# A change to a kernel

A Trainium2 kernel in Tile. Each change is traced through the code before it is run; then its result is given, and at the end why.

## The inputs

From the reference program:

~~~python
D_MODEL = 1024
BATCH = 1
SEQ = 512
DEPTH = 1
D_MIX = D_MODEL
HEAD_SIZE = 64
RWKV_DIM = D_MIX // 2
RWKV_HEADS = RWKV_DIM // HEAD_SIZE
POOL_DIM = D_MIX - RWKV_DIM
POOL_WINDOWS = (2, 4, 8, 16)
POOL_GROUPS = len(POOL_WINDOWS)
POOL_GROUP_DIM = POOL_DIM // POOL_GROUPS
DECAY_LORA = max(32, int(round(1.8 * D_MODEL ** 0.5 / 32)) * 32)
AAA_LORA = max(32, int(round(1.8 * D_MODEL ** 0.5 / 32)) * 32)
GATE_LORA = max(32, int(round(0.6 * D_MODEL ** 0.8 / 32)) * 32)
N_DIR = 2
RWKV_IN = 3 * RWKV_DIM + N_DIR * DECAY_LORA + N_DIR * AAA_LORA + GATE_LORA
D_IN = RWKV_IN + POOL_DIM
RWKV_SPLITS = (RWKV_DIM, 2 * RWKV_DIM, 3 * RWKV_DIM,
               3 * RWKV_DIM + N_DIR * DECAY_LORA,
               3 * RWKV_DIM + N_DIR * DECAY_LORA + N_DIR * AAA_LORA)
GN_EPS = 64e-5
RMS_EPS = 1e-5
N_KEYS = 128
N_EXPERTS = N_KEYS * N_KEYS
PEER_HEADS = 8
PEER_TOPK = 16
PEER_QDIM = 256
PEER_KHALF = PEER_QDIM // 2
PEER_BLOCK = 128
CHUNK = 64
N_PREV_CHUNKS = 8
def setup_inputs(seed=0):
    out = dict(first_inputs(seed))
    for name, value in second_inputs(seed + 1).items():
        if name != "x":
            out[name + "_2"] = value
    return out
def setup_inputs(seed=0):
    import zlib
    import numpy as np
    out = dict(_drawn_inputs(seed))
    spreads = {}
    factors = {'k_k': 3.299,
     'ln_x_w': 3.224,
     'ln_x_b': 3.119,
     'n1_g_2': 5.155,
     'n2_g_2': 5.327,
     'rel_bias_2': 4.732,
     'n3_g_2': 7.283,
     'nf_g_2': 2.781}
    for name, (base, spread) in spreads.items():
        noise = np.random.default_rng([zlib.crc32(name.encode()), seed]).standard_normal(out[name].shape)
        drawn = base * np.exp(spread * noise) if base else spread * noise
        out[name] = __import__('jax').numpy.asarray(drawn.astype(out[name].dtype))
    for name, factor in factors.items():
        out[name] = (out[name] * factor).astype(out[name].dtype)
    return out
~~~

## The kernel

This version passes the check below. Parts that the changes do not touch are left out, as marked.

~~~python
import math
from contextlib import ExitStack
import concourse.bass as bass
import concourse.tile as tile
from concourse import mybir
from concourse._compat import with_exitstack
F32 = mybir.dt.float32
F32R = mybir.dt.float32r
I32 = mybir.dt.int32
U32 = mybir.dt.uint32
AF = mybir.ActivationFunctionType
ALU = mybir.AluOpType
AX = mybir.AxisListType
PSUM = bass.MemoryType.PSUM
T = 512
D = 1024
KD = 8
# ... lines 18 to 20 left out
VEC = [
    ("norm1_w", 8), ("norm2_w", 8), ("norm_f_w", 8), ("n1_g_2", 8), ("n2_g_2", 8), ("n3_g_2", 8),
    ("nf_g_2", 8), ("mu0", 16), ("mu1", 16), ("w0", 8), ("a0", 8), ("k_k", 4), ("k_a", 4),
# ... lines 24 to 32 left out
NCST = 1090
# ... lines 34 to 39 left out
def tile_two_blocks(ctx: ExitStack, tc: tile.TileContext, a: dict, out: bass.AP, dbg=None):
    nc = tc.nc
    V, S, G, PE = nc.vector, nc.scalar, nc.gpsimd, nc.tensor
    if dbg and "wrap" in dbg:
        V, S, G, PE = (dbg["wrap"](e) for e in (V, S, G, PE))
    def mk(c, name, bufs, space=None, side=None):
        kw = dict(space=space) if space is not None else {}
# ... lines 47 to 53 stand in the diff
    V.memset(ones, 1.0)
    def vv(name, j):
        o = VOFF[name] + j
        return vec[:, o:o + 1]
    def tap(name, ap):
        if dbg and name in dbg:
            nc.sync.dma_start(dbg[name], ap)
    def split_r(hi, lo, src, eng):
        S.activation(hi, src, AF.Copy)
        eng.tensor_sub(lo, src, hi)
    nb = mk(ctx, "nb", 2)
    def scaled_split(hi, lo, x, g, eng=None):
        S.activation(hi, x, AF.Copy, scale=g)
        (eng or V).scalar_tensor_tensor(lo, x, g, hi, op0=ALU.mult, op1=ALU.subtract)
    def add_squares(acc, pool, tag, x, k, scale=1.0, bufs=None, eng=None):
        if k == 0:
            S.activation(acc, x, AF.Square, scale=scale)
            return
        sq = pool.tile([128, D if bufs else T], F32, tag=tag, name="sq", bufs=bufs)[:, :T]
        S.activation(sq, x, AF.Square, scale=scale)
        (eng or V).tensor_add(acc, acc, sq)
    def total(ps, acc):
        for t in range(4):
            PE.matmul(ps[:, t:t + 1], acc[:, t * 128:(t + 1) * 128], ones[:, 0:1], start=True, stop=True)
        return ps
    def inv_rms(ps, eps, mean=1.0 / D):
        ms = nb.tile([128, 4], F32, tag="ms", name="ms")
        V.tensor_scalar(ms, ps[:, :4], mean, eps, op0=ALU.mult, op1=ALU.add)
        S.activation(ms, ms, AF.Sqrt)
        rs = nb.tile([128, 4], F32, tag="rs", name="rs", bufs=3)
        V.reciprocal(rs, ms)
        return rs
    def spread(ps, rs, pool):
        for t in range(4):
            PE.matmul(ps[:, t * 128:(t + 1) * 128], rs[:, t:t + 1].to_broadcast([128, 128]), ident,
                      start=True, stop=True)
        rb = pool.tile([128, T], F32, tag="rb", name="rb")
        S.activation(rb, ps, AF.Copy)
        return rb
    class Lin:
        def __init__(self, pool, w, kd, loeng=None, bufs=3, rbufs=None, part=KD, k0=0):
            self.pool, self.w, self.kd, self.loeng, self.bufs = pool, w, kd, loeng or G, bufs
# ... lines 96 to 103 stand in the diff
                lo = self.pool.tile([128, self.part, 128], F32R, tag="wlo", name="wlo", bufs=self.bufs)
                split_r(hi[:, :n], lo[:, :n], raw[:, :n], self.loeng)
                self.ready[f, p] = (hi, lo)
        def mm(self, ps, f, xh, xl, m=128):
            if (f, 0) not in self.ready:
                self.load(f)
            n, last = 0, 3 * self.kd - 1
            for p, (k0, nk) in enumerate(self.parts):
                hi, lo = self.ready.pop((f, p))
                for w_, x_ in ((hi, xl), (lo, xh), (hi, xh)):
                    for k in range(nk):
                        PE.matmul(ps, w_[:, k, :m], x_[:, k0 + k, :], start=n == 0, stop=n == last)
                        n += 1
        def mm_rows(self, tiles, xh, xl):
            for _, f in tiles:
                if (f, 0) not in self.ready:
                    self.load(f)
            for p, (k0, nk) in enumerate(self.parts):
                got = [self.ready.pop((f, p)) for _, f in tiles]
                for k in range(nk):
                    for (ps, _), (hi, lo) in zip(tiles, got):
                        for n, (w_, x_) in enumerate(((hi, xl), (lo, xh), (hi, xh))):
                            PE.matmul(ps, w_[:, k, :], x_[:, k0 + k, :], start=k0 + k + n == 0,
                                      stop=k0 + k == self.kd - 1 and n == 2)
    dram = ctx.enter_context(tc.tile_pool(name="dram", bufs=1, space=bass.MemoryType.DRAM))
    xdram = a["xT"].rearrange("(k p) t -> p k t", p=128)
    x1_d = dram.tile([128, KD, T], F32, name="x1_d")
    cx1 = ctx.enter_context(ExitStack())
    with ExitStack() as c1:
        pooled_d = dram.tile([4, 128, T], F32, name="pooled_d")
        gate_d = dram.tile([4, 128, T], F32, name="gate_d")
        ppb = mk(c1, "ppb", 2, PSUM)
        ppf = mk(c1, "ppf", 2, PSUM)
        ppi = mk(c1, "ppi", 1, PSUM)
        ppz = mk(c1, "ppz", 1, PSUM)
        ppw = mk(c1, "ppw", 2, PSUM)
        lw = mk(c1, "lw", 1)
# ... lines 141 to 147 stand in the diff
        mu = lw.tile([128, 16], F32, name="mu")
        V.tensor_add(mu, vec[:, VOFF["mu0"]:VOFF["mu0"] + 16], vec[:, VOFF["mu1"]:VOFF["mu1"] + 16])
        V.tensor_scalar(mu, mu, -1.0, 1.0, op0=ALU.mult, op1=ALU.add)
        oma = lw.tile([128, 4], F32, name="oma")
        V.tensor_scalar(oma, vec[:, VOFF["k_a"]:VOFF["k_a"] + 4], -1.0, 1.0, op0=ALU.mult, op1=ALU.add)
        nkk_ = lw.tile([128, 4], F32, name="nkk_")
        V.tensor_scalar(nkk_, vec[:, VOFF["k_k"]:VOFF["k_k"] + 4], -1.0, None, op0=ALU.mult)
        cw = c1.enter_context(ExitStack())
        hp_ = mk(cw, "hp", 1, side="right")
        wp = mk(cw, "wp", 1, side="right")
        tw = mk(cw, "tw", 1, side="right")
        hi = hp_.tile([128, KD, T], F32R, name="hi")
        lo = hp_.tile([128, KD, T], F32R, name="lo")
        pad = hp_.tile([128, T + 2], F32, name="pad")
# ... lines 162 to 179 stand in the diff
            V.scalar_tensor_tensor(dst, pad[:m, 0:T], vv("mu0", f)[:m], dst, op0=ALU.mult, op1=ALU.add)
            V.scalar_tensor_tensor(dst, pad[:m, 2:T + 2], vv("mu1", f)[:m], dst, op0=ALU.mult, op1=ALU.add)
        sig = [tw.tile([m, T], F32, name=f"sig{m}") for m in (128, 32)]
        def gate():
            for i in range(4):
# ... lines 185 to 187 left out
                pg = psb(ppw)
# ... lines 189 to 191 left out
                S.activation(gt, pg, AF.Copy)
                nc.sync.dma_start(gate_d[i], gt)
        def pooling(g, ps):
            p = tw.tile([128, T + 32], F32, tag="pool0", name="pool0")
            G.memset(p[:, 0:16], 0.0)
            G.memset(p[:, T + 16:T + 32], 0.0)
# ... lines 198 to 211 left out
            nc.sync.dma_start(pw, a["pool_w"][g])
            ps2 = psb(ppw)
            PE.matmul(ps2, pw, m_, start=True, stop=True)
            pl = tw.tile([128, T], F32, tag="sh", name="pl", bufs=2)
            S.activation(pl, ps2, AF.Copy, scale=vv("pool_scale", g))
# ... lines 217 to 229 stand in the diff
                    t = rkv[n, i] = lw.tile([128, T], F32, tag=n, name=n, bufs=2 if n == "v" else 1)
                    shifted(ps, f, t)
                else:
                    t = tw.tile([128, T], F32, tag="sh", name="sh", bufs=2)
                    shifted(ps, f, t)
# ... lines 235 to 250 left out
        yb = mk(c1, "yb", 3)
        tp = mk(c1, "tp2", 1)
        sbd = mk(c1, "sbd", 1)
# ... lines 254 to 256 left out
        for t in zb:
            G.memset(t, 0.0)
        slots = [None, None]
        def open_slots(n, side):
            c = c1.enter_context(ExitStack())
            p = mk(c, f"slot{n}", 1, side=side)
            gb = [p.tile([128, 8, 128], F32, name=f"gb{n}{d}") for d in range(2)]
            for t in gb:
                G.memset(t, 0.0)
# ... lines 266 to 270 left out
        mlow = cst[:, C_ML:C_ML + 64]
        mx = cst[:, C_MX:C_MX + 128]
        def head_scale(pp, sq, eps):
            ps = psb(pp)
            for t in range(4):
                PE.matmul(ps[:, t * 2:t * 2 + 2], sq[:, t * 128:(t + 1) * 128], cst[:, C_IND:C_IND + 2],
                          start=True, stop=True)
            rs = tp.tile([128, 2, 8], F32, tag=f"rs{eps is None}", name="rs", bufs=2)
            if eps is None:
                S.activation(rs[:, 0], ps[:, :8], AF.Sqrt)
                V.tensor_scalar(rs[:, 0], rs[:, 0], 1e-12, None, op0=ALU.max)
            else:
                V.tensor_scalar(rs[:, 0], ps[:, :8], 1.0 / 64, eps, op0=ALU.mult, op1=ALU.add)
                S.activation(rs[:, 0], rs[:, 0], AF.Sqrt)
            V.reciprocal(rs[:, 1], rs[:, 0])
            pb = psb(pp)
            for t in range(4):
                for j in range(2):
                    PE.matmul(pb[j * 64:j * 64 + 64, t * 128:(t + 1) * 128],
                              rs[:, 1, t * 2 + j:t * 2 + j + 1].to_broadcast([128, 64]), ident,
                              start=True, stop=True)
            return pb
        def front(i):
            pool, gb, _ = slots[i % 2]
            qd = Q[i] = {}
            if i:
                for q, n in enumerate("rkv"):
# ... lines 298 to 305 left out
            G.tensor_scalar(rbo, bones, vv("r_k", i), None, op0=ALU.mult)
            sq = tp.tile([128, T], F32, tag="e2", name="sq")
            S.activation(sq, kT, AF.Square, scale=vv("k_k", i))
            nkk = tp.tile([128, T], F32, tag="nkk", name="nkk")
            pk_ = head_scale(ppf, sq, None)
            V.scalar_tensor_tensor(nkk, kT, nkk_[:, i:i + 1], pk_, op0=ALU.mult, op1=ALU.mult)
            sga = []
            for d in range(2):
                for n, (tag, b) in enumerate((("sg", "w0"), ("at", "a0"))):
                    pz = psb(ppf)
                    PE.matmul(pz, wup[:, d * 2 + n, :], lora[:, n, :], start=True, stop=True)
                    t = tp.tile([128, T], F32, tag=tag, name=tag, bufs=2)
                    S.activation(t, flip(pz) if d else pz, AF.Sigmoid, bias=vv(b, d * 4 + i))
# ... lines 319 to 321 left out
            for d in range(2):
# ... lines 323 to 327 left out
                V.tensor_tensor_scan(cs, cst[:, C_RSF:C_RSF + T], sg, 0.0, op0=ALU.mult, op1=ALU.add)
                en = tp.tile([128, T], F32, tag="e3", name="en")
                S.activation(en, cs, AF.Exp, scale=LAM)
                ex = tp.tile([128, 8, 65], F32, tag="e4", name="e4")
                G.memset(ex[:, :, 0:1], 1.0)
                S.activation(ex[:, :, 1:65], c8(cs), AF.Exp, scale=-LAM)
# ... lines 334 to 338 left out
                G.tensor_mul(rd[:, :, 64:128], ident2[:, None, :].to_broadcast([128, 8, 64]),
# ... lines 340 to 342 left out
                V.scalar_tensor_tensor(bt, fl(nkk), -1.0, at, op0=ALU.mult, op1=ALU.mult)
                V.tensor_mul(kb[:, :, 64:128], c8(bt), c8(en))
                V.tensor_scalar(at, at, vv("k_a", i), oma[:, i:i + 1], op0=ALU.mult, op1=ALU.add)
                V.tensor_mul(at, at, fl(kT))
                V.tensor_mul(kb[:, :, 0:64], c8(at), c8(en))
                for n, z in enumerate((zk, zb_)):
                    for js, t in halves(z):
                        S.activation(t, kb[js, :, n * 64:n * 64 + 64], AF.Copy)
                r_ = tp.tile([128, T], F32, tag="sg", name="r_", bufs=2)
                G.tensor_mul(r_, at, fl(rT))
# ... lines 353 to 357 left out
                for h in range(2):
                    cs_ = slice(h * 4, h * 4 + 4)
                    p = psb(ppf).rearrange("p (c t) -> p c t", t=128)
                    for c in range(4):
                        PE.matmul(p[:, c, :], za[:, h * 4 + c, :], kb[:, h * 4 + c, :], start=True, stop=True)
                    for js, t in halves(g_[:, cs_]):
                        V.tensor_tensor(t, p[js, :, 0:64], mlow[js, None, :].to_broadcast([64, 4, 64]), op=ALU.mult)
                    V.tensor_tensor(lc[:, d, cs_], p[:, :, 64:128], mlow[:, None, :].to_broadcast([128, 4, 64]),
                                    op=ALU.mult)
# ... lines 367 to 380 left out
        def invert(i):
# ... lines 382 to 415 left out
            G.memset(th, 0.0)
# ... lines 417 to 421 left out
            pp = psb(ppi)
# ... lines 423 to 428 left out
            pt = psb(ppi)
            for m in range(16):
                for q in range(4):
                    PE.matmul(pt[qsl[q], m * 32:m * 32 + 32], p1[qsl[q], m, :], dn[qsl[q], m, :],
                              start=True, stop=True, tile_position=(q * 32, q * 32))
            for q in range(4):
                S.activation(block(q, q % 2 * 32), m3(pt)[qsl[q]].rearrange("p (d c) s -> p d c s", d=2), AF.Copy)
            tn = inv.tile([128, 2, 16, 32], F32, tag="tr", name="tn")
            pn = psb(ppi)
# ... lines 438 to 441 left out
            for q in (1, 3):
                S.activation(tn[qsl[q], 0], m3(pn)[qsl[q]], AF.Copy)
            pp = psb(ppi)
# ... lines 445 to 448 left out
            for q in (0, 2):
                S.activation(tn[qsl[q], 1], m3(pp)[qsl[q]], AF.Copy)
            pp = psb(ppi)
# ... lines 452 to 456 left out
            for q in (1, 3):
                S.activation(block(q, 0), m3(pp)[qsl[q]].rearrange("p (d c) s -> p d c s", d=2), AF.Copy)
        def solve(i):
# ... lines 460 to 462 left out
            for d in range(2):
                u = qd[d]
                rd, x_, kc, at_, g_ = u["rd"], u["x"], u["kc"], u["at"], u["g"]
                for h in range(2):
                    cs_ = slice(h * 4, h * 4 + 4)
                    p = psb().rearrange("p (c t) -> p c t", t=128)
                    for c in range(4):
                        PE.matmul(p[:, c, :], th[:, h * 4 + c, d, :], x_[:, h * 4 + c, :], start=True, stop=True)
                    S.activation(x_[:, cs_], p, AF.Copy)
                for h in range(2):
                    cs_ = slice(h * 4, h * 4 + 4)
                    p = psb().rearrange("p (c t) -> p c t", t=128)
# ... lines 475 to 479 left out
                    p = psb().rearrange("p (c t) -> p c t", t=128)
# ... lines 481 to 488 left out
                for js, t in halves(z):
                    G.tensor_copy(t, c8(flip(vT) if d else vT)[js])
                for h in range(2):
                    cs_ = slice(h * 4, h * 4 + 4)
                    p = psb().rearrange("p (c t) -> p c t", t=128)
                    for c in range(4):
                        PE.transpose(p[:, c, :], z[:, h * 4 + c, :], ident)
                    S.activation(x_[:, cs_], p, AF.Copy)
                for h in range(2):
                    n = 4 - h
                    p = psb().rearrange("p (c t) -> p c t", t=128)
                    for c in range(n):
                        PE.matmul(p[:, c, :], g_[:, h * 4 + c, :], x_[:, h * 4 + c, :], start=True, stop=True)
                    if h == 0:
                        S.activation(th[:, 1, d, :], p[:, 0, :], AF.Copy)
                    S.activation(g_[:, h * 4 + 1 - h:h * 4 + n], p[:, 1 - h:n], AF.Copy)
        def chain(i):
            qd = Q[i]
            th = qd["th"]
            po = qd["po"] = psb()
# ... lines 509 to 526 left out
        def back(i):
# ... lines 528 to 532 left out
            S.activation(o, po, AF.Copy)
            pb = psb()
            PE.matmul(pb, cst[:, C_CEN:C_CEN + 128], o, start=True, stop=True)
            S.activation(o, pb, AF.Copy)
            sq = tp.tile([128, T], F32, tag="gn", name="sq")
            S.activation(sq, pb, AF.Square)
            pb = head_scale(ppb, sq, 64e-5)
            V.tensor_mul(o, o, pb)
            V.tensor_scalar(o, o, vv("ln_x_w", i), vv("ln_x_b", i), op0=ALU.mult, op1=ALU.add)
            V.tensor_add(o, o, qd["bon"])
            V.tensor_mul(o, o, gt)
        lcp = mk(c1, "lcp", 2)
        def inv_lc():
            return lcp.tile([128, 2, 8, 64], F32, tag="lc", name="lc")
        eyeb = cst[:, C_E32:C_E32 + 32]
# ... lines 548 to 563 stand in the diff
        xt = xp.tile([128, KD, T], F32, name="xt")
        for k in range(0, KD, 2):
            nc.sync.dma_start(xt[:, k:k + 2, :], xdram[:, k:k + 2, :])
        open_slots(1, "right")
        for i in range(1, 3):
            front(i)
# ... lines 570 to 574 left out
        wp = mk(c1, "wp3", 1)
        def split2(k, src, xh, xl, eng):
            split_r(xh[:, k, :], xl[:, k, :], src, eng)
        def project(k0, n, xh, xl, done=False):
            lin = Lin(wp, a["w_out"], n, bufs=3, part=4, k0=k0)
            for f in range(KD):
                ps = psb(ppw)
                lin.mm(ps, f, xh, xl)
                V.tensor_add(xt[:, f, :], xt[:, f, :], ps)
                if done:
                    scaled_split(hu[:, f, :], lu[:, f, :], xt[:, f, :], vv("norm2_w", f))
                    add_squares(done, wp, "pd", xt[:, f, :], f)
# ... lines 587 to 589 left out
        for k in range(4):
            t = wp.tile([128, T], F32, tag="pd", name="pd")
            nc.sync.dma_start(t, pooled_d[k])
            split2(k, t, ph, pl, G)
# ... lines 594 to 600 left out
        for k in range(4):
            split2(k, yt[k], ph, pl, V if k == 3 else G)
# ... lines 603 to 605 left out
        xu = mk(cx1, "xu", 1, side="right")
        hu = xu.tile([128, KD, T], F32R, name="hu")
        lu = xu.tile([128, KD, T], F32R, name="lu")
        sums = wp.tile([128, T], F32, name="sums")
        project(3, 1, ph[:, 3:], pl[:, 3:], done=sums)
        rb2 = spread(psb(ppi), inv_rms(total(psb(ppi), sums), 1e-5), xu)
        nc.sync.dma_start(x1_d, xt)
        tap("x1", xt)
# ... lines 614 to 617 left out
    hi = hb.tile([128, KD, T], F32R, name="hi")
    lo = hb.tile([128, KD, T], F32R, name="lo")
# ... lines 620 to 622 left out
    with ExitStack() as c1:
        pk = mk(c1, "pk", 1)
        pss = mk(c1, "pss", 2, PSUM)
        htok = pk.tile([128, D], F32, name="htok")
        acc = pk.tile([128, D], F32, name="acc")
# ... lines 628 to 631 left out
        G.memset(acc, 0.0)
# ... lines 633 to 635 left out
        def u_load(b):
            raw = wb.tile([128, KD, 128], F32, tag="wraw", name="uraw", bufs=3)
            nc.sync.dma_start(raw, a["peer_ut"][b])
            uh = wb.tile([128, KD, 128], F32R, tag="whi", name="uh")
            ul = wb.tile([128, KD, 128], F32R, tag="wlo", name="ul")
            split_r(uh, ul, raw, G)
            uld[b] = (uh, ul)
        def s_block(b):
# ... lines 644 to 650 left out
            for w_, x_ in ((uh, lo), (ul, hi), (uh, hi)):
                for k in range(KD):
# ... lines 653 to 664 left out
        def gather_dma(s, pool):
# ... lines 666 to 669 left out
            G.indirect_dma_start(out=r, out_offset=None, in_=tab,
                                 in_offset=bass.IndirectOffsetOnAxis(ap=idx[:, i:i + 1], axis=0))
        def gather(s):
            r = rows.pop(s)
            if s < 128:
                V.scalar_tensor_tensor(r, r, 1.0, htok, op0=ALU.mult, op1=ALU.mult, accum_out=act[:, s:s + 1])
# ... lines 676 to 678 left out
            else:
                V.scalar_tensor_tensor(acc, r, coef[:, s - 128:s - 127], acc, op0=ALU.mult, op1=ALU.add)
        with ExitStack() as c2:
            hp_ = mk(c2, "hp4", 1)
            pps = mk(c2, "pps4", 2, PSUM)
            ppt = mk(c2, "ppt4", 2, PSUM)
            ppg = mk(c2, "ppg4", 2, PSUM)
# ... lines 686 to 688 left out
            G.iota(io, pattern=[[1, 128]], base=0, channel_multiplier=0, allow_small_or_imprecise_dtypes=True)
# ... lines 690 to 699 left out
            with ExitStack() as c3:
                tp = mk(c3, "tp4q", 2)
                np_ = mk(c3, "np4", 3)
                lin = blin(a["wq"], KD)
                for f in range(2):
                    lin.load(f)
                def normed(k):
                    h = np_.tile([128, T], F32, tag="h", name="h")
                    V.scalar_tensor_tensor(h, xt[:, k, :], vv("norm2_w", k), rb2, op0=ALU.mult, op1=ALU.mult)
                    split_r(hi[:, k, :], lo[:, k, :], h, G)
# ... lines 710 to 718 stand in the diff
                    V.tensor_mul(q, ps, rb2)
                    ps = ppt.tile([128, 512], F32, tag="pt", name="ps")
                    for t in range(4):
                        PE.matmul(ps[:, t * 128:(t + 1) * 128], q[:, t * 128:(t + 1) * 128], keys[:, f, :],
                                  start=True, stop=True)
                    s_ = tp.tile([128, 4, 128], F32, tag="s", name="s", bufs=2)
                    S.activation(s_.rearrange("p t n -> p (t n)"), ps, AF.Copy)
                    for t in range(4):
                        top16(vals[:, t, f // 2, f % 2], ids[:, t, f // 2, f % 2], s_[:, t, :])
                    if f < KD:
                        normed(f)
            cx1.close()
            tp = mk(c2, "tp4", 2)
            def route(t):
# ... lines 733 to 758 left out
                V.tensor_scalar(late, abf[:, 0], 1.0, 8.0, op0=ALU.is_equal, op1=ALU.mult)
                V.tensor_add(ij[:, 1], ij[:, 1], late)
                e12 = tp.tile([128, 2, 8, 16], F32, tag="e12", name="e12", bufs=1)
                for p in range(2):
                    for hh in range(2):
# ... lines 764 to 767 left out
                        G.tensor_mul(oh, oh, idf[:, hs_, p, None, :].to_broadcast([128, 4, 16, 16]))
# ... lines 769 to 772 left out
                sm = tp.tile([128, 2, 8], F32, tag="sm", name="sm", bufs=1)
                V.tensor_reduce(sm[:, 0], gt, axis=AX.X, op=ALU.add)
                V.reciprocal(sm[:, 1], sm[:, 0])
                rb_ = sm[:, 1, :, None].to_broadcast([128, 8, 16])
                if t == NT_:
                    V.tensor_mul(gw.rearrange("p (h s) -> p h s", s=16), gt, rb_)
                    e_ = e12.rearrange("p q h s -> p q (h s)")
                    V.scalar_tensor_tensor(idx, e_[:, 0], 128.0, e_[:, 1], op0=ALU.mult, op1=ALU.add)
                    return None
                V.tensor_mul(gt, gt, rb_)
                pt = ppt.tile([128, 512], F32, tag="pt", name="pt")
                for n, src in enumerate((e12[:, 0], e12[:, 1], gt)):
                    PE.transpose(pt[:, n * 128:(n + 1) * 128], src.rearrange("p h s -> p (h s)"), ident)
                tr = tp.tile([128, 3, 128], F32, tag="gtr", name="gtr", bufs=2)
                S.activation(tr.rearrange("p a t -> p (a t)"), pt[:, :384], AF.Copy)
# ... lines 788 to 794 left out
            def gates(t, tr):
                for hf in range(128 // TS):
                    stg = tp.tile([128, 128, TS], F32, tag="stg", name="stg", bufs=2)
                    for q in range(TS // 4):
# ... lines 799 to 803 left out
                        for i in range(4):
                            V.tensor_scalar(o1[:, i, :], io, tr[:, 0, t0 + i:t0 + i + 1], tr[:, 2, t0 + i:t0 + i + 1],
                                            op0=ALU.is_equal, op1=ALU.mult)
# ... lines 807 to 809 left out
                        S.activation(stg[:, :, q * 4:q * 4 + 4], pg.rearrange("p t i -> p i t"), AF.Copy)
# ... lines 811 to 817 left out
        nx = mk(ctx, "nx", 2, side="right")
        xbig = mk(ctx, "xbig", 1, side="right")
        xt = xbig.tile([128, KD, T], F32, name="xt")
        nc.sync.dma_start(xt, x1_d)
        with ExitStack() as c2:
            vp_ = mk(c2, "vpool", 2)
            gp = mk(c2, "gp", 2)
            psv = mk(c2, "psv", 1, PSUM)
# ... lines 826 to 836 left out
            def v_hi(b):
                vh = vp_.tile([128, D], F32R, tag="vh", name="vh")
                S.activation(vh, vld[b], AF.Copy)
# ... lines 840 to 854 left out
            by_hand = c2.enter_context(ExitStack())
# ... lines 856 to 873 left out
            for b in range(128):
# ... lines 875 to 892 left out
                for t in range(NT_):
                    ts_ = slice(t * 128, (t + 1) * 128)
                    for q, (l_, r_) in enumerate(((gl, vh), (gh, vl), (gh, vh))):
# ... lines 896 to 900 left out
            for n in range(6):
                t = tok[n // 2][:, (n % 2) * 512:(n % 2) * 512 + 512]
                (S.activation(t, pv[n], AF.Copy) if n % 2 else V.tensor_copy(t, pv[n]))
            gc = gp.tile([128, KD], F32, name="gc", bufs=1)
            of, og = VOFF["norm_f_w"], VOFF["n1_g_2"]
            V.tensor_mul(gc, vec[:, of:of + KD], vec[:, og:og + KD])
            acc1 = gp.tile([128, D], F32, tag="row", name="acc1", bufs=8)[:, :T]
            acc2 = gp.tile([128, D], F32, tag="row", name="acc2", bufs=8)[:, :T]
            for k in range(KD):
                pt = pss.tile([128, 512], F32, tag="pss", name="pt")
                for t in range(4):
                    src = tok[t] if t < NT_ else acc
                    PE.transpose(pt[:, t * 128:(t + 1) * 128], src[:, k * 128:(k + 1) * 128], ident)
                V.tensor_add(xt[:, k, :], xt[:, k, :], pt)
                scaled_split(hi[:, k, :], lo[:, k, :], xt[:, k, :], gc[:, k:k + 1])
                add_squares(acc1, gp, "row", xt[:, k, :], k, bufs=8)
                add_squares(acc2, gp, "row", xt[:, k, :], k, vv("norm_f_w", k), bufs=8, eng=G)
            r1 = inv_rms(total(pss.tile([128, 512], F32, tag="pss", name="pn"), acc1), 1e-5)
            r2 = gp.tile([128, 4], F32, name="r2", bufs=1)
            V.tensor_mul(r2, r1, r1)
            V.tensor_mul(r2, r2, total(pss.tile([128, 512], F32, tag="pss", name="pn"), acc2)[:, :4])
            r2 = inv_rms(r2, 1e-6)
            V.tensor_mul(r2, r2, r1)
            rbf = spread(pss.tile([128, 512], F32, tag="pss", name="pn"), r1, nx)
            rb = spread(pss.tile([128, 512], F32, tag="pss", name="pn"), r2, nx)
    tap("x2", xt)
    def normed_f():
        for k in range(KD):
            V.scalar_tensor_tensor(xt[:, k, :], xt[:, k, :], vv("norm_f_w", k), rbf, op0=ALU.mult, op1=ALU.mult)
        tap("x3", xt)
    def follow(ppn, sqp, gname):
        acc = sqp.tile([128, T], F32, tag="acc", name="acc", bufs=1)
        def feed(k):
            if gname:
                scaled_split(hi[:, k, :], lo[:, k, :], xt[:, k, :], vv(gname, k))
            add_squares(acc, sqp, "sq", xt[:, k, :], k)
            if k == KD - 1:
                ps = total(ppn.tile([128, 512], F32, tag="ps", name="ps"), acc)
                feed.rs = inv_rms(ps, 1e-6)
                feed.rb = spread(ppn.tile([128, 512], F32, tag="ps", name="ps"), feed.rs, nx)
        return feed
    def ffn(wi, wo, rb, gname, first=None):
        with ExitStack() as c2:
            hp_ = mk(c2, "hpf", 1)
            tp = mk(c2, "tpf", 2)
            ppn = mk(c2, "ppnf", 2, PSUM)
            pps = mk(c2, "ppsf", 6, PSUM)
            dh = hp_.tile([128, 22, T], F32R, name="dh")
            dl = hp_.tile([128, 22, T], F32R, name="dl")
            lin = blin(wi, KD)
            lout = blin(wo, 22)
            order = [n * 22 + f for f in range(22) for n in range(2)]
            for n in range(3):
                lin.load(order[n])
            first_ps = [pps.tile([128, 512], F32, tag="ps", name="ps") for n in range(3)]
            lin.mm_rows(list(zip(first_ps, order)), hi, lo)
            def product(n):
                if n < 3:
                    ps = first_ps[n]
                else:
                    ps = pps.tile([128, 512], F32, tag="ps", name="ps")
                    lin.mm(ps, order[n], hi, lo)
                if n + 3 < 44:
                    lin.load(order[n + 3])
                return ps
            for f in range(22):
                pg = product(2 * f)
                pu = product(2 * f + 1)
                sg = tp.tile([128, T], F32, tag="sg", name="sg")
                V.tensor_mul(sg, pg, rb)
                S.activation(sg, sg, AF.Silu)
                up = tp.tile([128, T], F32, tag="up", name="up")
                V.tensor_mul(up, pu, rb)
                V.tensor_mul(sg, sg, up)
                split_r(dh[:, f, :], dl[:, f, :], sg, V)
                if f == 1 and first:
                    first()
            feed = follow(ppn, tp, gname)
            for f in range(KD):
                ps = pps.tile([128, 512], F32, tag="ps", name="ps")
                lout.mm(ps, f, dh, dl)
                V.scalar_tensor_tensor(xt[:, f, :], ps, 0.5, xt[:, f, :], op0=ALU.mult, op1=ALU.add)
                feed(f)
        return feed
    n2 = ffn(a["ffn1_w_in"], a["ffn1_w_out"], rb, "n2_g_2", normed_f)
# ... lines 986 to 992 stand in the diff
        ol_ = hp_.tile([128, 8, T], F32R, name="ol_")
        qka = hp_.tile([128, 4, 2, T], F32, name="qka")
        qki = hp_.tile([128, 5, T], F32, name="qki")
        va = hp_.tile([128, 4, T], F32, name="va")
        ga = [qka[:, f // 2, f % 2, :] for f in range(KD)]
        gb = [qki[:, f, :] for f in range(5)] + [va[:, f, :] for f in range(3)]
        def mm(lin_, f, xh, xl, pool=ppl, m=128):
            ps = pool.tile([128, 512], F32, tag="ps", name="ps")
            lin_.mm(ps[:m], f, xh, xl, m)
            return ps
        with ExitStack() as c2:
            qp = mk(c2, "qp", 1)
# ... lines 1005 to 1007 left out
            wi = qp.tile([128, 4, 8], F32, name="wi")
            tp = mk(c2, "tpa", 2)
            pps = mk(c2, "ppsa", 2, PSUM)
            ppt = mk(c2, "ppta", 2, PSUM)
            ppo = mk(c2, "ppoa", 1, PSUM)
            ppi = mk(c2, "ppia", 1, PSUM)
            lin.load(0)
# ... lines 1015 to 1022 left out
            def rows(f, dst, m=128):
                ps = mm(lin, f, hi, lo, m=m)
                if f + 1 < 40:
                    lin.load(f + 1)
                V.tensor_mul(dst, ps[:m], n2.rb[:m])
            def roped(f, dst):
                rows(f, dst)
                pr = ppt.tile([128, 512], F32, tag="pt", name="pr")
                PE.matmul(pr, rperm, dst, start=True, stop=True)
                t1 = tp.tile([128, T], F32, tag="r", name="t1", bufs=3)
                G.tensor_mul(t1, dst, rope[:, 0, :])
# ... lines 1034 to 1036 left out
            def tokens(f, dst, m=128, scale=1.0):
                fm = tp.tile([128, T], F32, tag="r", name="fm", bufs=3)
                rows(f, fm[:m], m)
                pt = ppt.tile([128, 512], F32, tag="pt", name="pt")
                for t in range(4):
                    PE.transpose(pt[:, t * m:(t + 1) * m], fm[:m, t * 128:(t + 1) * 128], ident[:m, :m])
                S.activation(dst, pt[:, :4 * m].rearrange("p (t m) -> p t m", m=m), AF.Copy, scale=scale)
            def select(qt):
# ... lines 1045 to 1047 left out
                for h in range(8):
                    js = slice((h % 2) * 64, (h % 2) * 64 + 64)
                    ps = ppi.tile([128, 512], F32, tag="ps", name="ps")
                    PE.matmul(ps[:, :n], qki[js, h // 2, ts_], qki[js, 4, :n], start=True, stop=True)
                    r = tp.tile([128, T], F32, tag="r", name="r", bufs=3)
                    S.activation(r[:, :n], ps[:, :n], AF.Relu, scale=0.125)
                    if h == 0:
                        V.tensor_scalar(sc[:, :n], r[:, :n], wi[:, qt, 0:1], None, op0=ALU.mult)
                    else:
                        V.scalar_tensor_tensor(sc[:, :n], r[:, :n], wi[:, qt, h:h + 1], sc[:, :n],
                                               op0=ALU.mult, op1=ALU.add)
# ... lines 1059 to 1063 left out
                V.tensor_scalar(sel[:, qt - 1, :n], sc[:, :n], -2.0e38, -1.0e30, op0=ALU.is_gt, op1=ALU.mult)
            def attend(br, i, qt, bias=None):
# ... lines 1066 to 1068 left out
                for j in range(2):
                    js = slice(j * 64, j * 64 + 64)
                    ps = pps.tile([128, 512], F32, tag="ps", name="ps")
# ... lines 1072 to 1076 left out
                        v_, v0, bs = vb, j * 64, sel[:, qt - 1, :n] if qt else quad
                    PE.matmul(ps[:, :n], q_, k_, start=True, stop=True)
                    p = tp.tile([128, T], F32, tag="p", name="p")
                    V.scalar_tensor_tensor(p[:, :n], ps[:, :n], 0.125, bs, op0=ALU.mult, op1=ALU.add)
                    sm = tp.tile([128, 4], F32, tag="sm", name="sm", bufs=4)
                    V.tensor_reduce(sm[:, 0:1], p[:, :n], axis=AX.X, op=ALU.max)
                    V.tensor_scalar(sm[:, 1:2], sm[:, 0:1], -1.0, None, op0=ALU.mult)
                    S.activation(p[:, :n], p[:, :n], AF.Exp, bias=sm[:, 1:2], accum_out=sm[:, 2:3])
                    V.reciprocal(sm[:, 3:4], sm[:, 2:3])
                    dg = tp.tile([128, 128], F32, tag="dg", name="dg")
                    V.tensor_scalar(dg, ident, sm[:, 3:4], None, op0=ALU.mult)
                    pt = ppt.tile([128, 512], F32, tag="pt", name="pt")
                    for kt in range(qt + 1):
                        ks = slice(kt * 128, (kt + 1) * 128)
                        PE.matmul(pt[:, ks], p[:, ks], dg, start=True, stop=True)
                    pn = tp.tile([128, T], F32, tag="pn", name="pn")
                    S.activation(pn[:, :n], pt[:, :n], AF.Copy)
                    for kt in range(qt + 1):
                        PE.matmul(po[js, :], v_[:, kt, v0:v0 + 64], pn[:, kt * 128:(kt + 1) * 128],
                                  start=kt == 0, stop=kt == qt)
                split_r(oh_[:, br * 4 + i, ts_], ol_[:, br * 4 + i, ts_], po, V)
            for f in range(5):
                roped(f, qki[:, f, :])
            tokens(5, wi, 8, 8 ** -0.5)
# ... lines 1101 to 1119 left out
                rows(32 + f, ga[f])
                if f % 4 == 3:
                    S.activation(qka[:, f // 2 - 1:f // 2 + 1], qka[:, f // 2 - 1:f // 2 + 1], AF.Sigmoid)
            for f in range(8):
                V.tensor_mul(ga[f], ga[f], mm(la, f, oh_[:, 0:4, :], ol_[:, 0:4, :]))
# ... lines 1125 to 1130 stand in the diff
            S.activation(qki, qki, AF.Sigmoid)
            S.activation(va[:, 0:3], va[:, 0:3], AF.Sigmoid)
            for f in range(KD):
                pb = mm(lb, f, oh_[:, 4:8, :], ol_[:, 4:8, :], pps)
                sg = tp.tile([128, T], F32, tag="sg", name="sg")
                V.tensor_mul(sg, gb[f], pb)
# ... lines 1137 to 1143 stand in the diff
                n3(f)
    tap("x5", xt)
    nf = ffn(a["ffn2_w_in"], a["ffn2_w_out"], n3.rb, None)
    with ExitStack() as c1:
        tp = mk(c1, "tpe", 4)
        ov = out.rearrange("(k p) t -> p k t", p=128)
        for k in range(KD):
            t = tp.tile([128, T], F32, tag="o", name="o")
            V.scalar_tensor_tensor(t, xt[:, k, :], vv("nf_g_2", k), nf.rb, op0=ALU.mult, op1=ALU.mult)
            nc.sync.dma_start(ov[:, k, :], t)
def _layout(inputs):
    import numpy as np
    f = {k: np.asarray(v) for k, v in inputs.items()}
    c = np.ascontiguousarray
    o = {}
    def cols(v):
        v = np.asarray(v).reshape(-1)
        n = -(-v.size // 128)
# ... lines 1162 to 1164 left out
    def lin(w):
# ... lines 1166 to 1171 left out
    o["w_in"] = lin(np.concatenate([w[:, :1952], np.zeros((D, 96), w.dtype), w[:, 1952:]], axis=1))
    up = np.zeros((4, 128, 4, 128), np.float32)
    for n, m in enumerate((f["w_up"][0], f["a_up"][0])):
# ... lines 1175 to 1181 left out
    cst = np.zeros((128, NCST), np.float32)
    o["ident"] = np.eye(128, dtype=np.float32)
    cst[:, C_BO:C_BO + 128] = p[:, None] // 64 == p[None] // 64
    cst[:, C_CEN:C_CEN + 128] = np.eye(128) - (p[:, None] // 64 == p[None] // 64) / 64
    s = p[:, None] % 64
    cst[:, C_I2:C_I2 + 64] = s == i64
    cst[:, C_MX:C_MX + 64] = s <= i64
    cst[:, C_MX + 64:C_MX + 128] = 1.0
    cst[:, C_ML:C_ML + 64] = i64 < s
    cst[:, C_E32:C_E32 + 32] = p[:, None] % 32 == p[None, :32]
    cst[:, C_M16:C_M16 + 32] = (p[:, None] % 32 >= 16) & (p[None, :32] < 16)
    cst[:, C_IND:C_IND + 2] = p[:, None] // 64 == np.arange(2)[None]
    t = np.arange(T)
    cst[:, C_RSF:C_RSF + T] = t % 64 != 0
    o["cst"] = cst
    ic = np.zeros((4, 128, T), np.float32)
    for g, win in enumerate((2, 4, 8, 16)):
# ... lines 1199 to 1201 left out
    o["w_out"] = lin(f["w_out"][0])
    o["wq"] = lin(f["peer_wq"][0])
# ... lines 1204 to 1207 left out
    for n in ("ffn1", "ffn2"):
        o[n + "_w_in"] = lin(f[n + "_w_in_2"][0])
        o[n + "_w_out"] = lin(f[n + "_w_out_2"][0])
    w = f["w_in_2"][0]
    qa, ka, va, qb, kb, vb, qi, ki, wi, ga, gb = np.split(w, np.cumsum(
# ... lines 1213 to 1216 left out
    o["w_in_2"] = lin(np.concatenate(
        [qi, ki, ki, wi, np.zeros((D, 120), w.dtype)] + [m[:, c_] for c_ in cut for m in (qa, ka, va)]
        + [kb, vb, qbp, gb, ga], axis=1))
    o["w_a"] = lin(f["w_branch_a_2"][0])
    o["w_b"] = lin(f["w_branch_b_2"][0].reshape(8, 64, D)[pair].reshape(512, D))
    o["w_out_2"] = lin(f["w_out_2"][0])
# ... lines 1223 to 1256 left out
~~~

## The check

Each version is built for the chip and then run in the instruction-level simulator with its race detector on. The run must end, and the outputs must be finite and agree with the reference within bounds. A version can fail by a data race, a semaphore race, a deadlock, NaN or inf, wrong values, a read of memory that it has not written, or a refusal by the build. The simulator fills memory that was never written with NaN and refuses most reads of bytes that still belong to an earlier tile. Tile gives a tile its slot at its first write; tiles of one tag take their slots in the order in which the code first writes them, while other ready work may be reordered; a deadlock over slots is found when the kernel is built.

## Change 1, to the kernel above

~~~diff
--- before.py
+++ after.py
@@ -47,7 +47,6 @@
         return c.enter_context(tc.tile_pool(name=name, bufs=bufs, side=side, reuse_waits="tile", **kw))
     const = mk(ctx, "const", 1)
     ident = const.tile([128, 128], F32, name="ident")
-    nc.sync.dma_start(ident, a["ident"])
     vec = const.tile([128, NVEC], F32, name="vec")
     nc.sync.dma_start(vec, a["vec"])
     ones = const.tile([128, 128], F32, name="ones")
@@ -96,8 +95,9 @@
             self.rbufs, self.part, self.k0 = rbufs or bufs, part, k0
             self.parts = [(k, min(part, kd - k)) for k in range(0, kd, part)]
             self.ready = {}
-        def load(self, f):
-            for p, (k0, n) in enumerate(self.parts):
+        def load(self, *fs):
+            for p, f in [(p, f) for p in range(len(self.parts)) for f in fs]:
+                k0, n = self.parts[p]
                 raw = self.pool.tile([128, self.part, 128], F32, tag="wraw", name="wraw", bufs=self.rbufs)
                 nc.sync.dma_start(raw[:, :n], self.w[f, :, self.k0 + k0:self.k0 + k0 + n, :])
                 hi = self.pool.tile([128, self.part, 128], F32R, tag="whi", name="whi", bufs=self.bufs)
@@ -141,7 +141,6 @@
         def psb(p=ppb):
             return p.tile([128, 512], F32, tag="ps", name="ps")
         cst = lw.tile([128, NCST], F32, name="cst")
-        nc.sync.dma_start(cst, a["cst"])
         bones = cst[:, C_BO:C_BO + 128]
         ident2 = cst[:, C_I2:C_I2 + 64]
         lora = lw.tile([128, 2, T], F32, name="lora")
@@ -162,18 +161,23 @@
         V.memset(pad[:, 0:1], 0.0)
         V.memset(pad[:, T + 1:T + 2], 0.0)
         lin = Lin(wp, a["w_in"], KD, loeng=V, bufs=3, part=2)
+        order = [12, 13, 4, 0, 8, 5, 1, 9, 6, 2, 10, 7, 3, 11, 14, 15, 16, 17, 18, 19]
         with ExitStack() as c3:
             xp = mk(c3, "xp", 2)
             for k in range(KD):
                 xk = xp.tile([128, T], F32, tag="xk", name="xk", bufs=4)
                 nc.sync.dma_start(xk, xdram[:, k, :])
                 if k == 0:
-                    lin.load(12)
+                    lin.load(*order[:2])
                     acc = xp.tile([128, T], F32, name="acc", bufs=1)
                 scaled_split(hi[:, k, :], lo[:, k, :], xk, vv("norm1_w", k))
                 add_squares(acc, xp, "sq", xk, k)
+            nc.sync.dma_start(ident, a["ident"])
+            nc.sync.dma_start(cst, a["cst"])
             rs = inv_rms(total(psb(ppb), acc), 1e-5)
         rb1 = spread(psb(ppb), rs, hp_)
+        first_ps = [psb(ppw) for n in range(2)]
+        lin.mm_rows([(first_ps[n], order[n]) for n in range(2)], hi, lo)
         def shifted(ps, f, dst, m=128):
             V.tensor_mul(pad[:m, 1:T + 1], ps[:m, :], rb1[:m])
             S.activation(dst, pad[:m, 1:T + 1], AF.Copy, scale=mu[:m, f:f + 1])
@@ -217,13 +221,15 @@
             nc.sync.dma_start(pooled_d[g], pl)
         rkv = {}
         rkv_d = dram.tile([3, 3, 128, T], F32, name="rkv_d")
-        order = [12, 13, 4, 0, 8, 14, 15, 19, 5, 18, 1, 17, 9, 16, 6, 2, 10, 7, 3, 11]
         def w_in(n):
             f = order[n]
-            if n + 1 < len(order):
+            if n < 2:
+                ps = first_ps[n]
+            else:
+                ps = psb(ppw)
+                lin.mm(ps, f, hi, lo)
+            if 1 <= n and n + 1 < len(order):
                 lin.load(order[n + 1])
-            ps = psb(ppw)
-            lin.mm(ps, f, hi, lo)
             if f < 12:
                 n, i = "rkv"[f // 4], f % 4
                 if i == 0:
@@ -548,16 +554,16 @@
         mlo = cst[:, C_M16:C_M16 + 32]
         inv = mk(c1, "inv", 1)
         open_slots(0, None)
-        for n in range(5):
+        for n in range(8):
             w_in(n)
         front(0)
         invert(0)
         solve(0)
         chain(0)
-        for n in range(5, 8):
+        for n in range(20, 20):
             w_in(n)
         back(0)
-        for n in range(8, 20):
+        for n in range(20, 20):
             w_in(n)
         cw.close()
         xp = mk(cx1, "xp3", 1, side="right")
@@ -710,9 +716,14 @@
                     pt = ppt.tile([128, 512], F32, tag="pt", name="pt")
                     PE.transpose(pt[:, :128], h[:, ND:], ident)
                     S.activation(htok[:, k * 128:(k + 1) * 128], pt[:, :128], AF.Copy)
+                first_ps = [pps.tile([128, 512], F32, tag="ps", name="ps") for n in range(2)]
+                lin.mm_rows([(first_ps[f], f) for f in range(2)], hu, lu)
                 for f in range(16):
-                    ps = pps.tile([128, 512], F32, tag="ps", name="ps")
-                    lin.mm(ps, f, hu, lu)
+                    if f < 2:
+                        ps = first_ps[f]
+                    else:
+                        ps = pps.tile([128, 512], F32, tag="ps", name="ps")
+                        lin.mm(ps, f, hu, lu)
                     if f + 2 < 16:
                         lin.load(f + 2)
                     q = tp.tile([128, T], F32, tag="q", name="q")
@@ -986,7 +997,7 @@
     tap("x4", xt)
     with ExitStack() as c1:
         hp_ = mk(c1, "hpm", 1)
-        ppl = mk(c1, "ppl", 2, PSUM)
+        ppl = mk(c1, "ppl", 2, PSUM, side="right")
         lin = blin(a["w_in_2"], KD)
         la, lb = blin(a["w_a"], 4), blin(a["w_b"], 4)
         oh_ = hp_.tile([128, 8, T], F32R, name="oh_")
@@ -1125,6 +1136,7 @@
         with ExitStack() as c2:
             mp = mk(c2, "mp", 1)
             tp = mk(c2, "tpg", 2)
+            ppn = mk(c2, "ppnm", 2, PSUM)
             pps = mk(c2, "ppsg", 4, PSUM)
             mh = mp.tile([128, KD, T], F32R, name="mh")
             ml = mp.tile([128, KD, T], F32R, name="ml")
@@ -1137,7 +1149,7 @@
                 V.tensor_add(sg, sg, ga[f])
                 split_r(mh[:, f, :], ml[:, f, :], sg, V)
             lo2 = blin(a["w_out_2"], KD)
-            n3 = follow(mk(c2, "ppnm", 1, PSUM), tp, "n3_g_2")
+            n3 = follow(ppn, tp, "n3_g_2")
             for f in range(KD):
                 ps = mm(lo2, f, mh, ml, pps)
                 V.tensor_add(xt[:, f, :], xt[:, f, :], ps)
~~~

### Trace

**Step 1. The hunks.**
1. `ident` loses its early DMA.
2. `Lin.load` takes several `fs` and loads part-major (tags wraw/whi/wlo).
3. `cst` loses its early DMA.
4. `order` moves up with a new sequence. `lin.load(*order[:2])` is issued at k == 0, the DMAs of `ident` and `cst` follow the k loop, and two ppw banks `first_ps` are filled by `mm_rows`.
5. `w_in` takes `first_ps` for n < 2, and `lin.load(order[n + 1])` now follows the matmul.
6. The driver loops become `range(8)`, `range(20, 20)`, `range(20, 20)`. They were `range(5)`, `range(5, 8)`, `range(8, 20)`.
7. The wq loop does f = 0, 1 through `mm_rows` into two pps banks.
8. `ppl` moves to the right side of PSUM.
9. `ppnm` opens before `ppsg`, with 2 bufs.
10. `follow` takes that `ppn`.

**Step 2. Moved DMAs of ident and cst.** Does any reader precede the write? `total` reads `ones`, which `V.memset(ones, 1.0)` fills. The first printed reader of `ident` is `spread(psb(ppb), rs, hp_)`, after the `with c3` block that now holds the DMA. `bones = cst[:, ...]` and `ident2` are only slices, and their data is used in `front`. The writes come first in program order, and Tile orders the reads on them.

**Step 3. load with two columns.** For w_in, kd = 8 and part = 2, so there are four parts. `load(12, 13)` writes (p0,12), (p0,13), (p1,12), (p1,13), up to (p3,13): eight tiles over bufs = 3. Can the slots deadlock? `mm_rows` consumes p0 of both columns, then p1 of both, which is the write order. At p0 it needs two tiles, with the third slot holding (p1,12). After p0's matmuls two slots come free for (p1,13) and (p2,12). The fourth tile's first write waits for matmuls that need hi and lo, but the splits of xk take no such slot and may be scheduled ahead. The slot order matches consumption to the last part, p3.

**Step 4. first_ps banks and the new w_in.** In c1, ppb 2 + ppf 2 + ppi 1 + ppz 1 + ppw 2 = 8 banks. `first_ps` takes both ppw banks. Trip n = 0 uses `first_ps[0]` and loads nothing. n = 1 uses `first_ps[1]` and loads order[2] = 4. n = 2 calls `psb(ppw)`, whose bank comes free once `shifted` or its counterpart has read `first_ps[0]`. n = 7 runs order[7] = 9 and loads order[8] = 6. The start flags hold: `k0 + k + n == 0` is the first matmul for each bank, and the two banks differ.

**Step 5. The driver loops.** Which columns are still computed? `for n in range(8)` gives order[0..7] = 12, 13, 4, 0, 8, 5, 1, 9. Both `for n in range(20, 20)` loops run zero times. In the earlier version the three loops covered 0..19. Now n = 8..19 has no printed call: columns 6, 2, 10, 7, 3, 11, 14, 15, 16, 17, 18, 19. Could an omitted line call them? Omitted lines are the same in both versions, and the printed loops of the old version already ran all 20, so a second set of calls there has no purpose.

**Step 6. Who needs those columns?** Columns below 12 are r/k/v: `"rkv"[f // 4], f % 4`. Those computed are i = 0 (4, 0, 8) and i = 1 (5, 1, 9). For i = 2 and 3 nothing goes to `rkv_d`, yet `front(i)` takes its `if i:` branch over "rkv" for `range(1, 3)` and onwards, where the fetch itself is among the omitted lines. That leaves two thirds of the rows of `rkv_d` without a writer.

**Step 7. gate_d and pooled_d.** Columns 14 to 19 are the gate LoRA input (`sig`, with heights 128 and 32) and the four pooling groups. `gate()` holds the printed write `nc.sync.dma_start(gate_d[i], gt)`, and `pooling` holds `nc.sync.dma_start(pooled_d[g], pl)`. The lines of w_in that call them are omitted, but with lora taking 12 and 13 and r/k/v taking 0..11, only 14..19 can feed them. Could columns 12 or 13 trigger them? `sig` and the pooling sums need projections of their own columns, and those matmuls do not run.

The readers remain. `nc.sync.dma_start(t, pooled_d[k])` is printed in the w_out phase for k = 0..3, with nothing written there. `back` ends with `V.tensor_mul(o, o, gt)`, and its fetch of gt is omitted. The missing pooled write is enough on its own: a read of a DRAM tile that no instruction wrote. Whether the builder notices the tile without a writer, or the simulator meets the unwritten bytes, is not settled by the printed lines.

**Step 8. Leftover load.** w_in(7) loads column 6, whose tiles are never popped by `mm`. Four parts go into three slots: each of the first three is released after its split's accesses with no matmul reader, so the fourth can take a slot. That is waste and does not block.

**Step 9. wq loop.** `first_ps` uses both pps banks, and `mm_rows` reads `hu, lu`, which `project(..., done=sums)` filled. At f = 2 `pps.tile` waits for `V.tensor_mul(q, ps, rb2)` of f = 0. The part size inside `blin` is omitted; the loads of f = 0 and 1 are the ones already issued before. The printed loads and pops agree column by column.

**Step 10. PSUM sides.** Attention: pps 2 + ppt 2 + ppo 1 + ppi 1 + ppl 2 = 8. Merge: ppnm 2 + ppsg 4 + ppl 2 = 8. `follow` needs two tag "ps" tiles for `total` and `spread`, and it now has two banks. Both sums meet the eight 2 KiB banks of the Trainium skill's PSUM page exactly.

**Step 11. Weighing.** The restructured loads, banks and late constants hold up. The emptied driver loops leave twelve projections undone, so `pooled_d`, and by the same count the gates and two r/k/v groups, should be read without ever being written, on every schedule. The forecast is a read of unwritten memory. NaN further on, or a builder refusal of the unwritten tile, are the nearest alternatives. The rest of the change is careful scheduling work, so it does not look like a stub.

Verdict before the run: it reads memory that it has not written, or goes out of bounds (chance of passing: 3 in 100).

### Result

The version produced NaN or inf.

~~~text
NonfiniteError: gate_d_70 has 65536 nan elements, 100%
~~~

## Trying a fix

Steps 5 and 7 found it: `gate_d_70` is `gate_d`, and 65536 is 128 × 512, one whole unwritten plane. The repair must run n = 8 to 19 before `back(0)`, since the new `order` puts 14 and 15 there; the middle loop does.

~~~diff
--- before.py
+++ after.py
@@ -561,5 +561,5 @@
         solve(0)
         chain(0)
-        for n in range(20, 20):
+        for n in range(8, 20):
             w_in(n)
         back(0)
~~~

Every entry of `order` now runs once, and the gate and pooling writes precede `back(0)`; all r/k/v groups are computed before `front(1)`. `w_in(7)` leaves column 6 loaded, which `w_in(8)` pops, and `w_in(19)` loads nothing. PSUM totals are unchanged. The risk lies in left-out lines of `w_in` and in later phases that the NaN hid, such as `mm_rows` for wq. The build already finished, which weighs against a slot deadlock there. Chance of passing: 88 in 100.

The patched version passed the check.

The run confirms the fault: with `range(8, 20)` before `back(0)` the check passes, though the patched version was not run on a chip. The patch cures it, keeping `order` and every hunk but one emptied loop. That the gate writes precede `back(0)` leans on left-out `w_in` lines. The "must" of the try is too strict: `back(0)` needs the gate columns 14 and 15, at n = 14 and 15, while n = 16 to 19, the pooling groups, could run in the last loop after it (not run). `range(20)` in the first loop would mend it too (not run).

## Why change 1 failed

Every slice of a DRAM scratch tile needs its write before the first stage that reads it. The rule comes from the code, with the check's statement that unwritten memory holds NaN. Before the change the loops 0..4, 5..7 and 8..19 covered the whole list, and the old `order` had 14 and 15 at n = 5 and 6, ahead of `back(0)`. A chip would be harmed too: `back` would multiply by whatever that DRAM held.

The trace in hindsight. Step 5 decided it, and step 7 traced it to `gate_d`, `pooled_d` and their readers. Step 11 ranked NaN only as a near alternative to a read error; the result settles step 7's doubt about how unwritten DRAM shows. Step 7 rightly called the missing `pooled_d` write enough on its own; the message names `gate_d` because `back(0)` is met before the w_out phase. The `gate()` call and the fetches of `gt` and `rkv_d` rest on left-out lines. The patched version also runs the missing r/k/v and pooling columns, since its loops cover 0..19; the leftover load of step 8 is then consumed by `w_in(8)`.

To carry over. When a change reorders a work list or alters the ranges of the loops that walk it, list the indices each loop runs and check that every DRAM scratch slice is written before the first stage that reads it.
